# A change to a kernel

A Trainium2 kernel in raw Bass. Each change is traced through the code before it is run; then its result is given, and at the end why.

## The inputs

From the reference program:

~~~python
D_MODEL = 1024
BATCH = 1
SEQ = 1024
DEPTH = 1
CHUNK = 64
Q_BLOCK = 128
HEAD_DIM = 64
N_HEADS_FOX = 8
N_HEADS_DSA = 8
IDX_HEADS = 8
IDX_DIM = 64
TOPK_MAX = 256
ROPE_THETA = 10000.0
N_GROUPS = 4
EXPERTS_PER_GROUP = 8
N_EXPERTS = N_GROUPS * EXPERTS_PER_GROUP
TOP_K_INNER = 2
D_EXPERT = 512
EPS = 1e-6
W_FOX = N_HEADS_FOX * HEAD_DIM
W_DSA = N_HEADS_DSA * HEAD_DIM
IN_SPLITS = (W_FOX, W_FOX, W_FOX, N_HEADS_FOX,
             W_DSA, HEAD_DIM, HEAD_DIM,
             IDX_HEADS * IDX_DIM, IDX_DIM, IDX_HEADS,
             D_MODEL, D_MODEL)
IN_COLS = 3 * W_FOX + N_HEADS_FOX + W_DSA + 2 * HEAD_DIM + IDX_HEADS * IDX_DIM + IDX_DIM + IDX_HEADS + 2 * D_MODEL
POOL_WINDOWS = (2, 4, 8, 16)
POOL_GROUPS = len(POOL_WINDOWS)
POOL_WIDTH = D_MODEL // 2
POOL_GROUP_DIM = POOL_WIDTH // POOL_GROUPS
RNN_WIDTH = D_MODEL
RNN_HEADS = 16
RNN_HEAD_DIM = RNN_WIDTH // RNN_HEADS
RNN_CONV = 4
LRU_C = 8.0
D_FF = 3 * D_MODEL
FFN_CONV = 3
PLE_DIM = 256
N_BRANCH = 2
def setup_inputs(seed=0):
    out = dict(first_inputs(seed))
    for name, value in second_inputs(seed + 1).items():
        if name != "x":
            out[name + "_2"] = value
    return out
def setup_inputs(seed=0):
    import zlib
    import numpy as np
    out = dict(_drawn_inputs(seed))
    spreads = {}
    factors = {'norm1_g': 4.293,
     'b_gate': 8.0,
     'qn_fox': 8.0,
     'kn_fox': 8.0,
     'qn_dsa': 8.0,
     'kn_dsa': 8.0,
     'router_b_grp': 33.189,
     'router_b_exp': 30.842,
     'b_rg_gates_2': 21.748,
     'ffn_conv_b_2': 5.176,
     'g_ple_gate_2': 8.0,
     'g_ple_post_2': 3.818,
     'norm2_g': 3.838,
     'g_mix_pre_2': 2.877,
     'g_mix_post_2': 3.319,
     'pool_scale_2': 3.786,
     'g_ffn_post_2': 3.512}
    for name, (base, spread) in spreads.items():
        noise = np.random.default_rng([zlib.crc32(name.encode()), seed]).standard_normal(out[name].shape)
        drawn = base * np.exp(spread * noise) if base else spread * noise
        out[name] = __import__('jax').numpy.asarray(drawn.astype(out[name].dtype))
    for name, factor in factors.items():
        out[name] = (out[name] * factor).astype(out[name].dtype)
    return out
~~~

## The kernel

This version passes the check below. Parts that the changes do not touch are left out, as marked.

~~~python
from contextlib import ExitStack
import numpy as np
import concourse.bass as bass
from concourse import mybir
F32 = mybir.dt.float32
F32R = mybir.dt.float32r
BF16 = mybir.dt.bfloat16
I32 = mybir.dt.int32
ACT = mybir.ActivationFunctionType
ALU = mybir.AluOpType
AX = mybir.AxisListType
ds = bass.ds
P = 128
D = 1024
T = 1024
KD = D // P
NB = T // P
HALF = 512
# ... lines 19 to 21 left out
EPS = 1e-6
# ... lines 23 to 26 left out
D_FF = 3072
# ... lines 28 to 39 left out
class Chain:
# ... lines 41 to 46 left out
    def count(self, ins):
# ... lines 48 to 74 left out
N0 = {}
_at = 0
for _name, _n in ITEMS:
    N0[_name] = _at
# ... lines 79 to 83 left out
def program(nc, A, out):
    alloc = nc.alloc_sbuf_tensor_at
    sems, suffix = {}, ""
    def S(name):
        if name not in sems:
            sems[name] = nc.alloc_semaphore(name=name + suffix)
        return sems[name]
# ... lines 91 to 100 left out
    o_bh, o_bl, o_c = o_b, o_b + 32768, o_b + 65536
    o_t = place(16384)
    wraw = alloc("wraw", [P, 2, KD, P], F32, offset=o_raw)
    whi = alloc("whi", [P, 2, KD, P], F32R, offset=o_whi)
    wlo = alloc("wlo", [P, 2, KD, P], F32R, offset=o_wlo)
    Ah = alloc("Ah", [P, KD, T], F32R, offset=o_ah)
    Al = alloc("Al", [P, KD, T], F32R, offset=o_al)
    Bh = alloc("Bh", [P, KD, T], F32R, offset=o_bh)
    Bl = alloc("Bl", [P, KD, T], F32R, offset=o_bl)
    C = alloc("C", [P, KD, T], F32, offset=o_c)
    TT = alloc("TT", [P, 4, T], F32, offset=o_t)
    def small(name, shape, dt=F32):
        n = int(np.prod(shape[1:])) * (2 if dt == BF16 else 4)
        return alloc(name, shape, dt, offset=place((n + 31) // 32 * 32))
# ... lines 115 to 117 left out
    meanD = small("meanD", [P, P])
# ... lines 119 to 126 left out
    eps = small("eps", [P, 1])
# ... lines 128 to 130 left out
    one = small("one", [P, 1])
    small_end = at
    def vec(name, j=0, n=1):
        return VEC[:, VCOL[name] + j:VCOL[name] + j + n]
# ... lines 135 to 216 left out
    G12 = alloc("G12", [P, 2, NB, D], F32, offset=o_bl)
    RG = alloc("RG", [P, KD, T], F32, offset=o_bh)
    UP = alloc("UP", [P, 4, T], F32, offset=o_bl)
    bdr = alloc("bdr", [P, 2, 8, P], F32, offset=o_bl + 16384)
    bdh = alloc("bdh", [P, 2, P], F32R, offset=o_bl + 24576)
    bdl = alloc("bdl", [P, 2, P], F32R, offset=o_bl + 25600)
    R3 = RG[:, 7, :]
    pwr = alloc("pwr", [P, 4, P], F32, offset=o_bh + 20480)
    pwh = alloc("pwh", [P, 4, P], F32R, offset=o_bh + 22528)
    pwl = alloc("pwl", [P, 4, P], F32R, offset=o_bh + 24576)
# ... lines 227 to 232 stand in the diff
    X3 = alloc("X3", [P, KD, T], F32, offset=o_al)
    PL = RG
    assert at <= 229344, at
    acc = [nc.alloc_psum_tensor(f"acc{i}", [P, T], F32) for i in range(2)]
    XX = nc.alloc_psum_tensor("XX", [P, T], F32)
    X = [XX[:, i * HALF:(i + 1) * HALF] for i in range(2)]
    Y = nc.alloc_psum_tensor("Y", [P, T], F32)
    dram = lambda name, shape, dt=F32: nc.dram_tensor(name, shape, dt).ap()
    x0T = dram("x0T", [D, T])
    gates1 = dram("gates1", [2 * D, T])
# ... lines 243 to 248 left out
    x3T = dram("x3T", [D, T])
    tiles = lambda t: t.rearrange("(m p) n -> p m n", p=P)
    w_land = [S("w_land0"), S("w_land1")]
    w_lo, w_used = S("w_lo"), S("w_used")
    acc_free = [S("acc_free0"), S("acc_free1")]
# ... lines 254 to 258 left out
    W2 = A["w_in_2"][0].rearrange("(k p) n -> p k n", p=P)
    WPO = A["w_pool_out_2"][0].rearrange("(k p) n -> p k n", p=P)
    WRO = A["w_rg_out_2"][0].rearrange("(k p) n -> p k n", p=P)
    WO = A["w_o_2"][0].rearrange("(k p) n -> p k n", p=P)
    WUP = A["w_up_2"][0].rearrange("(k p) n -> p k n", p=P)
    WDN = A["w_down_2"][0].rearrange("(k p) n -> p k n", p=P)
    WPG = A["w_ple_gate_2"][0].rearrange("(k p) n -> p k n", p=P)
    WPP = A["w_ple_proj_2"][0].rearrange("(k p) n -> p k n", p=P)
    landed = {}
    count = [0, 0]
# ... lines 269 to 275 stand in the diff
    chains = {}
    def chain(e, name):
        if name not in chains:
            chains[name] = Chain(e, S(f"{name}_step"))
        chains[name].e = e
        return chains[name]
    taken = [0, 0]
    def take(r):
        taken[r] += 1
        return taken[r] - 1 or None
    def product_run(pe, n0, n, ih, il, k=KD, k0=0):
        with pe.Fori(0, n // 2) as i:
            for r in range(2):
                product(pe, n0 + 2 * i + r, r, ih, il, k, k0, free=i + taken[r])
        taken[0] += n // 2
        taken[1] += n // 2
    def load(sp, n, r, src, k=KD, m=P, first=False, part=0):
        if not first:
            sp.wait_ge(w_lo, n - 1)
        sp.dma_start(wraw[:, r, 0:k, part:part + m], src).then_inc(w_land[r], 16)
    def load_run(sp, n0, n, src_of, k=KD):
        with sp.Fori(0, n // 2) as i:
            for r in range(2):
                load(sp, n0 + 2 * i + r, r, src_of(2 * i + r), k)
    def split(pool, n, r, land, k=KD, m=P, first=False):
        ch = chain(pool, "pool")
        pool.wait_ge(w_land[r], land)
        if not first:
            pool.wait_ge(w_used, n - 1)
        ch(pool.tensor_tensor(whi[:, r, 0:k, 0:m], wraw[:, r, 0:k, 0:m], one[:, 0:1].unsqueeze(2).broadcast_to([P, k, m]),
                              ALU.mult))
        pool.tensor_tensor(wlo[:, r, 0:k, 0:m], wraw[:, r, 0:k, 0:m], whi[:, r, 0:k, 0:m].bitcast(F32),
                           ALU.subtract).then_inc(w_lo, 1)
    def split_run(pool, n0, n, k=KD):
        ch = chain(pool, "pool")
        with pool.Fori(0, n // 2) as i:
            ch.enter(i, 2)
            for r in range(2):
                split(pool, n0 + 2 * i + r, r, i * 16 + landed[n0 + r], k)
            ch.leave(n // 2)
    def product(pe, n, r, ih, il, k=KD, k0=0, m=P, free=None, ready=None, after=None, ahead=None):
        pe.wait_ge(w_lo, n + 1)
        if free is not None:
            pe.wait_ge(acc_free[r], free)
        for j in range(k):
            if ahead is not None:
                ahead(j)
            if ready is not None:
                pe.wait_ge(ready[0], ready[1] + j + 1)
# ... lines 325 to 332 left out
        last.then_inc(w_used, 1)
# ... lines 334 to 349 left out
    def _(pool):
        ch = chain(pool, "pool")
        for t, v in ((one, 1.0), (eps, EPS), (ident, 0.0), (identb, 0.0), (causb, 0.0), (strict, 1.0), (onesb, 1.0),
                     (meanD, 1.0 / D), (meanH, 0.0)):
            ch(pool.memset(t[:], v))
        ch(pool.memset(meanH[0:HD, 0:HD], 1.0 / HD))
        ch(pool.memset(meanH[HD:P, HD:P], 1.0 / HD))
        for t in (ident, identb):
            ch(pool.affine_select(out=t[:], in_=t[:], compare_op=ALU.not_equal, fill=1.0, base=0,
                                  pattern=[[-1, P]], channel_multiplier=1))
        ch(pool.affine_select(out=causb[:], in_=causb[:], compare_op=ALU.is_ge, fill=NEG, base=0,
                              pattern=[[-1, P]], channel_multiplier=1))
        ch(pool.affine_select(out=strict[:], in_=strict[:], compare_op=ALU.is_gt, fill=0.0, base=0,
                              pattern=[[1, P]], channel_multiplier=-1))
        pool.sem_inc(S("setup"), 1)
    @block.sync
    def _(sp):
# ... lines 367 to 377 left out
        sp.dma_start(fb[:], A["b_fgt"].broadcast_to([P, NH])).then_inc(S("vec_in"), 16)
        sp.dma_start(posi[:], A["positions"].broadcast_to([P, T])).then_inc(S("pos_in"), 16)
# ... lines 380 to 387 left out
        sp.dma_start(tiles(x0T), C[:]).then_inc(S("x0T_st"), 16)
    @block.tensor
    def _(pe):
        pe.wait_ge(S("setup"), 1)
        pe.wait_ge(S("vec_in"), 16 * N_VEC)
        for t, n in enumerate(VROWS):
            last = pe.transpose(X[0][:, t * P:t * P + n], vrows[0:n, t, :], ident[0:n, 0:n])
        last.then_inc(S("setup"), 1)
        pe.wait_ge(S("x_in"), 16 * NB)
        for m in range(KD):
            free = take(m % 2)
            if free is not None:
                pe.wait_ge(acc_free[m % 2], free)
            for b in range(NB):
                last = pe.transpose(acc[m % 2][:, b * P:(b + 1) * P], xrows[:, b, m * P:(m + 1) * P], ident[:])
            last.then_inc(S("xT_ps"), 1)
    @block.scalar
    def _(act):
        ch = chain(act, "act")
        act.wait_ge(S("setup"), 3)
        ch(act.activation(cact[:, 0, :], vec("c", 0, 8), ACT.Sigmoid))
        act.sem_inc(S("setup"), 1)
        for m in range(KD):
            act.wait_ge(S("xT_ps"), m + 1)
            ch(act.activation(C[:, m, :], acc[m % 2][:], ACT.Copy))
            act.sem_inc(acc_free[m % 2], 1)
            act.sem_inc(S("xT_done"), 1)
    @block.vector
    def _(dve):
        ch = chain(dve, "dve")
# ... lines 418 to 431 left out
    LN_EXP = "natural_log_exp_and_others"
    def mean_square(tag, src, tmp, wait, summed=0, on_pe=False):
        @block.scalar
        def _(act):
            ch = chain(act, "act")
            act.preload_act_table_set(LN_EXP)
            for m in range(KD):
                wait(act, m)
                if m >= 2:
                    act.wait_ge(S(tag + "_sum"), m - 1)
                ch(act.activation(tmp[:, m % 2, :], src[:, m, :], ACT.Square))
                act.sem_inc(S(tag + "_sq"), 1)
            root(act, tag, tmp[:, 2, :], (tag + "_sum", KD) if on_pe else (tag + "_mean", 1))
        @block.tensor
        def _(pe):
            if not on_pe:
                pe.wait_ge(S(tag + "_sum"), KD)
            for m in range(KD if on_pe else 1):
                if on_pe:
                    pe.wait_ge(S(tag + "_sq"), m + 1)
                add_mean(pe, tmp[:, m % 2 if on_pe else 2, :], m == 0, m == KD - 1 or not on_pe,
                         tag + ("_sum" if on_pe else "_mean"))
        @block.vector
        def _(dve):
            ch = chain(dve, "dve")
            for m in range(KD if on_pe else summed, KD):
                dve.wait_ge(S(tag + "_sq"), m + 1)
                if m == 0:
                    ch(dve.tensor_copy(tmp[:, 2, :], tmp[:, 0, :]))
                else:
                    ch(dve.tensor_tensor(tmp[:, 2, :], tmp[:, 2, :], tmp[:, m % 2, :], ALU.add))
                dve.sem_inc(S(tag + "_sum"), 1)
            newton_step(dve, ch, tag, tmp[:, 2, :], tmp[:, 3, :])
    def add_mean(pe, squares, first, last, done):
        for h in range(2):
            ins = pe.matmul(Y[:, h * HALF:(h + 1) * HALF], meanD[:], squares[:, h * HALF:(h + 1) * HALF],
                            start=first, stop=last)
        ins.then_inc(S(done), 1)
    def root(act, tag, r, mean_done):
        ch = chain(act, "act")
        act.wait_ge(S(mean_done[0]), mean_done[1])
        ch(act.activation(r, Y[:], ACT.Ln, bias=eps[:]))
        ch(act.activation(r, r, ACT.Exp, scale=-0.5))
        act.sem_inc(S(tag + "_root"), 1)
    def newton_step(dve, ch, tag, r, t, to=None):
        dve.wait_ge(S(tag + "_root"), 1)
# ... lines 478 to 483 stand in the diff
        if dve is not None:
            dve.wait_ge(S(tag + "_hi"), m + 1)
            dve.scalar_tensor_tensor(Al[:, m, :], C[:, m, :], gain(m), Ah[:, m, :].bitcast(F32), ALU.mult, ALU.subtract)\
               .then_inc(S(tag + "_lo"), 1)
    def normed(tag, src, rstd, gain, shift, dh, dl, wait, keep=False):
        @block.vector
        def _(dve):
            ch = chain(dve, "dve")
            def scale(m):
                ch(dve.scalar_tensor_tensor(src[:, m, :], src[:, m, :], gain(m), rstd, ALU.mult, ALU.mult))
                dve.sem_inc(S(tag + "_scaled"), 1)
            def low(m):
                dve.wait_ge(S(tag + "_hi"), m + 1)
                if shift is None or keep:
                    low_part = dve.tensor_tensor(dl[:, m, :], src[:, m, :], dh[:, m, :].bitcast(F32), ALU.subtract)
                else:
                    low_part = dve.scalar_tensor_tensor(dl[:, m, :], src[:, m, :], shift(m), dh[:, m, :].bitcast(F32),
                                                        ALU.add, ALU.subtract)
                low_part.then_inc(S(tag + "_lo"), 1)
            wait(dve)
            scale(0)
            scale(1)
# ... lines 506 to 510 left out
        def _(act):
            for m in range(KD):
                act.wait_ge(S(tag + "_scaled"), m + 1)
                if keep:
                    chain(act, "act")(act.activation(src[:, m, :], src[:, m, :], ACT.Identity, bias=shift(m)))
                if shift is None or keep:
                    high_part = act.activation(dh[:, m, :], src[:, m, :], ACT.Copy)
                else:
                    high_part = act.activation(dh[:, m, :], src[:, m, :], ACT.Identity, bias=shift(m))
                high_part.then_inc(S(tag + "_hi"), 1)
    N1T = alloc("N1T", [P, 4, T], F32, offset=o_bh)
    mean_square("n1", C, N1T, lambda act, m: act.wait_ge(S("xT_done"), m + 1) if m else act.wait_ge(S("xT_ps"), 8),
                on_pe=True)
    @block.tensor
    def _(pe):
        for q in range(2):
            ada_columns(pe, TT[:, 2 + q, :], X[1][:, (1 - q) * 8:(1 - q) * 8 + 8], q + 1)
    def n1_wait(dve):
        dve.wait_ge(S("x0T_st"), 16)
    normed("n1", C, N1T[:, 2, :], lambda m: gm[:, 0, m:m + 1], lambda m: MOD[:, m:m + 1], Ah, Al, n1_wait)
# ... lines 531 to 534 left out
    def swap_halves(act, dst, src, done):
        for q in range(4):
            act.dma_start(dst[32 * q:32 * q + 32, :], src[32 * (q ^ 1):32 * (q ^ 1) + 32, :]).then_inc(done, 16)
# ... lines 538 to 553 left out
    DOTS_FROM = 4
    def dots_after(tile):
        first = max(0, 2 * (KD * tile - DOTS_FROM))
# ... lines 557 to 586 left out
    def _(pool):
        for n in range(Q0 + 12):
            split(pool, n, n % 2, landed[n], m=HD + 16 if n == 5 else P, first=n < 2)
    @block.tensor
    def _(pe):
# ... lines 592 to 595 left out
        def mean_of(src, bank, done):
# ... lines 597 to 599 left out
            last.then_inc(S(done), 1)
# ... lines 601 to 659 left out
    def _(act):
        ch = chain(act, "act")
        def out_of(n, *parts):
            act.wait_ge(w_used, n + 1)
            for dst, src, func, kw in parts:
                ch(act.activation(dst, src, func, **kw))
            act.sem_inc(acc_free[n % 2], 1)
# ... lines 667 to 690 left out
        rows = Y[:].rearrange("p (b n) -> p b n", b=NB)
# ... lines 692 to 716 left out
        def gate(j):
            act.wait_ge(w_used, G0 + j + 1)
# ... lines 719 to 721 left out
            act.sem_inc(acc_free[j % 2], 1)
            act.sem_inc(S("gate_done"), 1)
        def count_above(i):
            act.wait_ge(S("mid"), i + 1)
            for b in BY_ACT:
                ch(act.activation(junk_act[:, 0:SCW[b]], SCb[b], ACT.Sign, bias=bs[:, 2, b - 2:b - 1],
                                  scale=-1.0, accum_out=bs[:, 3, b - 2:b - 1]))
# ... lines 729 to 783 left out
    def _(dve):
        ch = chain(dve, "dve")
# ... lines 786 to 807 left out
        z, e, l, t, fz, before = (FZ[:, k, :, :] for k in (0, 1, 2, 3, 4, 5))
# ... lines 809 to 834 left out
        lo, goal, half_mid, above_hi = (X[1][:, 8 * k:8 * k + 6] for k in range(4))
        low, high, mid, cnt, need, hi, few, many = (bs[:, k, 0:6] for k in range(8))
# ... lines 837 to 909 left out
    def _(sp):
        sp.wait_ge(S("nF_st"), 16)
        sp.wait_ge(w_used, N0["qkd"] + 12)
        def forget_sums(j):
            if j >= 2:
                sp.wait_ge(S("s_max"), 2 * NB * (j - 1))
            for h in (2 * j, 2 * j + 1):
                sp.dma_start(nFb[h % 4][:], nFd[h:h + 1, :].broadcast_to([P, T])).then_inc(S("nF_in"), 16)
# ... lines 918 to 927 left out
    def _(pe):
        def scores(u):
            kind, j, b = units[u]
            for e in range(2):
                pe.wait_ge(acc_free[e], take(e))
# ... lines 933 to 986 left out
    def _(dve):
        ch = chain(dve, "dve")
        def biased(s):
# ... lines 990 to 996 left out
            bias = nFb[(2 * j + s % 2) % 4][:, 0:w] if kind == "fox" else SCb[b]
            ch(dve.tensor_tensor_reduce(Pb[s % 6][:, 0:w], acc[s % 2][:, 0:w], bias, -SCALE, 3e38, ALU.add, ALU.min,
                                        nmax(s)))
            dve.sem_inc(acc_free[s % 2], 1)
# ... lines 1001 to 1031 left out
    def _(act):
        ch = chain(act, "act")
# ... lines 1034 to 1038 left out
        def turned(s):
            if s >= 4:
                act.wait_ge(S("pv"), s // 2 - 1)
            for i, (c, n) in enumerate(groups[s]):
                g = g0[s] + i
                act.wait_ge(S("p_turned"), g + 1)
                act.activation(PT[s % 4][:, c:c + n, :], X[g % 2][:, 0:n * P].rearrange("p (a b) -> p a b", b=P),
                               ACT.Copy).then_inc(S("pt_ready"), 1)
        def out_of_bank(u):
# ... lines 1048 to 1051 left out
            act.activation(dst[:, j, cols], Y[:, cols], ACT.Copy).then_inc(S("o_out"), 1)
# ... lines 1053 to 1065 left out
        for j in range(8):
            src = OF if j < 4 else OD
            act.activation(Ah[:, j, :], src[:, j % 4, :], ACT.Copy).then_inc(S("o_hi"), 1)
    @block.vector
    def _(dve):
        ch = chain(dve, "dve")
        for j in range(8):
            dve.wait_ge(S("o_hi"), 8 if j == 4 else j + 1)
            src = OF if j < 4 else OD
            ch(dve.tensor_tensor(Al[:, j, :], src[:, j % 4, :], Ah[:, j, :].bitcast(F32), ALU.subtract))
            dve.sem_inc(S("o_lo"), 1)
    @block.sync
    def _(sp):
# ... lines 1079 to 1082 left out
        def gate_pair(m, r):
            for g in range(2):
                sp.dma_start(TT[:, 2 * r + g, :], gates1[ds(m * P + g * D, P), :]).then_inc(S(f"gate_in{r}"), 16)
# ... lines 1086 to 1095 left out
        sp.dma_start(C[:], tiles(x0T)).then_inc(S("x0T_in"), 16)
        def x1_out(m):
# ... lines 1098 to 1100 left out
            sp.dma_start(x1T[m * P:(m + 1) * P, :], C[:, m, :]).then_inc(S("x1T_st"), 16)
        for m in range(KD):
            load(sp, N0["wout"] + m, m % 2, WOUT[:, :, m * P:(m + 1) * P])
            if m == 2:
# ... lines 1105 to 1107 left out
                sp.dma_start(rbias[:, 0:N_GRP], A["router_b_grp"].broadcast_to([P, N_GRP])).then_inc(S("rt_in"), 16)
                sp.dma_start(rbias[:, N_GRP:], A["router_b_exp"].broadcast_to([P, N_EXP])).then_inc(S("rt_in"), 16)
            if m >= 3:
                x1_out(m - 3)
        for m in range(KD - 3, KD):
            x1_out(m)
            if m == KD - 2:
                sp.wait_ge(w_used, N0["wout"] + 8)
                sp.dma_start(rI[:], A["from_end"].broadcast_to([P, N_EXP])).then_inc(S("rt2_in"), 16)
                sp.dma_start(rTk[:], A["result_row"]).then_inc(S("rt2_in"), 16)
                sp.dma_start(rNo[:], A["no_row"].broadcast_to([P, P])).then_inc(S("rt2_in"), 16)
    @block.gpsimd
    def _(pool):
        split_run(pool, N0["proj"], 16, k=4)
        split_run(pool, N0["wout"], 8)
# ... lines 1123 to 1161 left out
    def _(dve):
        ch = chain(dve, "dve")
        with dve.Fori(0, 4) as i:
            ch.enter(i, 8)
            for r in range(2):
                m = 2 * i + r
                dve.wait_ge(S(f"gate_in{r}"), i * 32 + 32)
                for g in range(2):
                    dve.wait_ge(w_used, 2 * m + N0["proj"] + g + 1)
                    ch(dve.tensor_tensor(TT[:, 2 * r + g, :], TT[:, 2 * r + g, :], acc[g][:], ALU.mult))
                    dve.sem_inc(acc_free[g], 1)
# ... lines 1173 to 1205 left out
        ch = chain(act, "act")
# ... lines 1207 to 1267 left out
        ch = chain(act, "act")
# ... lines 1269 to 1273 left out
        ch(act.activation(root2, root2, ACT.Exp, scale=-0.5))
# ... lines 1275 to 1283 left out
    def _(dve):
        ch = chain(dve, "dve")
# ... lines 1286 to 1296 left out
        def scaled_row(b):
            dve.wait_ge(S("h2_turned"), b + 1)
            ch(dve.scalar_tensor_tensor(hrow[:, b, :], acc[b % 2][:], root2[:, b:b + 1], SHROW[:], ALU.mult, ALU.add))
            dve.sem_inc(acc_free[b % 2], 1)
# ... lines 1301 to 1308 left out
        top, first, gap, p2, norm, gw = (rS[:, k, :] for k in range(6))
# ... lines 1310 to 1333 left out
        number, taken_by, after, before = (rNt[:, k, :] for k in range(4))
# ... lines 1335 to 1395 left out
    def _(sp):
# ... lines 1397 to 1428 left out
        sp.dma_start(RG[:], tiles(x1T)).then_inc(S("x1T_in"), 16)
# ... lines 1430 to 1512 left out
    def _(act):
# ... lines 1514 to 1518 left out
        def rows_hi(s):
            act.wait_ge(S("x_turned"), s + 1)
            turned_rows(lambda k, src: act.activation(XTh[:, k, :], src, ACT.Copy).then_inc(S("x_hi"), 1))
        def high_up(s, q, first=False):
# ... lines 1523 to 1525 left out
            act.activation(mhi[:, q, :], mraw[:, q, :], ACT.Copy).then_inc(S("up_hi"), 1)
        def high_down(s, j):
            act.wait_ge(S(f"m_land{UPS + j}"), s * 16 + 16)
            act.wait_ge(S("down_used"), s * 4 + j + 1)
            act.activation(mhi[:, UPS + j, :], mraw[:, UPS + j, :], ACT.Copy).then_inc(S("down_hi"), 1)
        def result(s):
            act.wait_ge(S("down_used"), s * 4 + 8)
            act.wait_ge(S("ys_free"), s + 1)
            act.activation(YO[:], acc[1][:], ACT.Copy).then_inc(S("y_out"), 1)
        def slot(s, first=False, last=False):
# ... lines 1536 to 1539 left out
            act.activation(SG[:], acc[0][:, 0:FE], ACT.Silu).then_inc(S("silu"), 1)
# ... lines 1541 to 1546 left out
            act.activation(HTh[:], Y[:, 0:HALF].rearrange("p (m n) -> p m n", m=4), ACT.Copy).then_inc(S("h_hi"), 1)
# ... lines 1548 to 1552 left out
        slot(0, first=True)
        with act.Fori(1, end) as s:
            slot(s)
        slot(end, last=True)
# ... lines 1557 to 1560 left out
    def _(dve):
# ... lines 1562 to 1575 left out
        def place(s):
            dve.wait_ge(S("ys_free"), s + 1)
            dve.tensor_copy(IDD[:], DST[:, ds(s, 1)]).then_inc(S("slot_dst"), 1)
# ... lines 1579 to 1586 left out
        def slot(s, first=False, last=False):
# ... lines 1588 to 1591 left out
            dve.tensor_tensor(Hm[:], SG[:], acc[0][:, FE:], ALU.mult).then_inc(S("hidden"), 1)
            rows_lo(s + 1)
            if not last:
                dve.wait_ge(S("xs_in"), s * 16 + 32)
                dve.tensor_copy(IDC[:], IDX[:, ds(s + 2, 1)]).then_inc(S("slot_rows"), 1)
# ... lines 1597 to 1601 left out
            dve.tensor_tensor(HTl[:], Y[:, 0:HALF].rearrange("p (m n) -> p m n", m=4), HTh[:].bitcast(F32),
                              ALU.subtract).then_inc(S("h_lo"), 1)
        end = last_slot(dve)
        slot(0, first=True)
        with dve.Fori(1, end) as s:
            slot(s)
        slot(end, last=True)
        place(end)
    def sum_rows(dve, b):
        ch = chain(dve, "dve")
# ... lines 1612 to 1617 left out
    def _(sp):
        sp.wait_ge(S("experts_done"), 1)
        for b in range(NB):
            sp.dma_start(G12[:, :, b, :], ys.rearrange("(k b p) n -> b p k n", k=2, p=P)[b]).then_inc(S(f"y_in{b}"), 16)
    @block.vector
    def _(dve):
        for b in range(3):
            sum_rows(dve, b)
    stage.close()
    lasting = [n for n in sems if n.startswith(("w_", "acc_free", "y_in")) or n in ("x1T_in", "y_sum", "act_step", "dve_step", "pool_step")]
# ... lines 1628 to 1631 left out
    block = stage.enter_context(nc.Block())
    turn_banks = (acc[1], XX)
    gain3 = lambda m: vec("g_mix_pre_2", m)
    def raw_out(act, g):
        act.wait_ge(w_used, N0["pool"] + g + 1)
        chain(act, "act")(act.activation(UP[:, g, :], acc[g % 2][:], ACT.Copy))
        act.sem_inc(acc_free[g % 2], 1)
        act.sem_inc(S("u_out"), 1)
    @block.sync
    def _(sp):
# ... lines 1642 to 1644 left out
        for m in range(KD):
            sp.wait_ge(S("x2_done"), m + 1)
            sp.dma_start(x2T[m * P:(m + 1) * P, :], C[:, m, :]).then_inc(S("x2T_st"), 16)
        sp.dma_start(pfix[:].rearrange("p g n -> p (g n)"), A["pool_fix"].broadcast_to([P, 64])).then_inc(S("fix_in"), 16)
# ... lines 1649 to 1659 left out
    def _(pool):
        ch = chain(pool, "pool")
        for j in range(4):
            split(pool, N0["pool"] + j, j % 2, landed[N0["pool"] + j])
            if j == 1:
                pool.wait_ge(S("y_turned"), KD)
                ch(pool.memset(bdr[:], 0.0))
                pool.sem_inc(S("bd_zero"), 1)
        split_run(pool, N0["rx"], 8)
        pool.wait_ge(S("pw_in"), 16)
        ch(pool.tensor_tensor(pwh[:], pwr[:], one[:, 0:1].unsqueeze(2).broadcast_to([P, 4, P]), ALU.mult))
        ch(pool.tensor_tensor(pwl[:], pwr[:], pwh[:].bitcast(F32), ALU.subtract))
        pool.sem_inc(S("pw_split"), 1)
        split_run(pool, N0["g2"], 16)
        split_run(pool, N0["rg"], 8)
# ... lines 1675 to 1693 left out
    def _(act):
        ch = chain(act, "act")
        act.preload_act_table_set(LN_EXP)
        for m in range(KD):
            act.wait_ge(S("x2_done"), m + 1)
            split_rows("n3", m, act=act, gain=gain3)
        for m in range(KD):
            if m >= 2:
                act.wait_ge(S("n3_sum"), m - 1)
            act.activation(TT[:, m % 2, :], C[:, m, :], ACT.Square).then_inc(S("n3_sq"), 1)
        for g in range(2):
            raw_out(act, g)
        root(act, "n3", R3, ("n3_mean", 1))
        for g in range(2, 4):
            raw_out(act, g)
    @block.vector
    def _(dve):
        ch = chain(dve, "dve")
# ... lines 1712 to 1768 left out
    def _(act):
        ch = chain(act, "act")
# ... lines 1771 to 1777 left out
        def gate_tile(j, r):
            act.wait_ge(S("gate_raw"), 2 * j + r + 1)
            ch(act.activation(TT[:, 2 + r, :], TT[:, 2 + r, :], ACT.Sigmoid))
            act.dma_start(gates2[ds(j * 2 * P + r * P, P), :], TT[:, 2 + r, :]).then_inc(S(f"gates2_st{r}"), 16)
# ... lines 1782 to 1803 left out
            act.sem_inc(S("mult"), 1)
# ... lines 1805 to 1812 left out
        for j in range(KD):
            if j < 4:
                act.wait_ge(S("pooled"), j + 1)
                act.activation(Bl2[:, j, :], UP[:, j, :], ACT.Copy).then_inc(S("d_hi"), 1)
# ... lines 1817 to 1820 left out
            act.activation(Bh[:, j, :], C[:, j, :], ACT.Copy).then_inc(S("lru_hi"), 1)
    @block.vector
    def _(dve):
        ch = chain(dve, "dve")
# ... lines 1825 to 1866 left out
        for j in range(8):
            r = j % 2
            dve.wait_ge(w_used, N0["rx"] + j + 1)
            x, u = C[:, j, :], TT[:, 2 + r, :]
            ch(dve.tensor_tensor(u, acc[r][:], R3, ALU.mult))
            dve.sem_inc(acc_free[r], 1)
# ... lines 1873 to 1882 left out
        def gate_raw(j, r):
            dve.wait_ge(w_used, 2 * j + N0["g2"] + r + 1)
            dve.wait_ge(S(f"gates2_st{r}"), j * 16 + 16)
            ch(dve.tensor_tensor(TT[:, 2 + r, :], acc[r][:], R3, ALU.mult))
            dve.sem_inc(acc_free[r], 1)
# ... lines 1888 to 1921 left out
        for j in range(KD):
            u = TT[:, j % 2, :]
            dve.wait_ge(w_used, N0["rg"] + j + 1)
            ch(dve.tensor_tensor(u, acc[j % 2][:], R3, ALU.mult))
            dve.sem_inc(acc_free[j % 2], 1)
# ... lines 1927 to 1932 left out
            if j < 4:
                dve.wait_ge(S("d_hi"), j + 1)
                ch(dve.tensor_tensor(Bl[:, j, :], UP[:, j, :], Bl2[:, j, :].bitcast(F32), ALU.subtract))
                dve.sem_inc(S("d_lo"), 1)
            dve.wait_ge(S("lru_hi"), j + 1)
            ch(dve.tensor_tensor(Cl[:, j, :], C[:, j, :], Bh[:, j, :].bitcast(F32), ALU.subtract))
            dve.sem_inc(S("lru_lo"), 1)
    @block.sync
    def _(sp):
        def weights(m):
            load(sp, 2 * m + N0["mix"], 0, WPO[:, :, ds(m * P, P)], k=4)
            load(sp, 2 * m + N0["mix"] + 1, 1, WRO[:, :, ds(m * P, P)])
        def gate_pair(m, r):
            for g in range(2):
                sp.dma_start(TT[:, 2 * r + g, :], gates2[ds(m * P + g * D, P), :]).then_inc(S(f"gate_in{r}"), 16)
        for m in range(2):
            weights(m)
        sp.wait_ge(S("lru_lo"), KD)
        for r in range(2):
            sp.wait_ge(S(f"gates2_st{r}"), 16 * 9)
        for m in range(2):
            gate_pair(m, m)
        with sp.Fori(1, 4) as i:
            for r in range(2):
# ... lines 1957 to 1963 stand in the diff
    @block.gpsimd
    def _(pool):
        ch = chain(pool, "pool")
        with pool.Fori(0, 8) as i:
            ch.enter(i, 2)
# ... lines 1969 to 1975 stand in the diff
        product(pe, N0["mix"], 0, Bl, Bl2, 4, free=take(0))
        product(pe, N0["mix"] + 1, 1, Bh, Cl, free=take(1), ready=(S("lru_lo"), 0))
        with pe.Fori(0, 7) as m:
            product(pe, 2 * m + N0["mix"] + 2, 0, Bl, Bl2, 4, free=m + taken[0])
            product(pe, 2 * m + N0["mix"] + 3, 1, Bh, Cl, free=m + taken[1])
        taken[0] += 7
# ... lines 1982 to 1988 stand in the diff
        with dve.Fori(0, 4) as i:
            ch.enter(i, 8)
            for r in range(2):
                m = 2 * i + r
                dve.wait_ge(S(f"gate_in{r}"), i * 32 + 32)
                for g in range(2):
                    dve.wait_ge(w_used, 2 * m + N0["mix"] + g + 1)
                    ch(dve.tensor_tensor(TT[:, 2 * r + g, :], TT[:, 2 * r + g, :], acc[g][:], ALU.mult))
                    dve.sem_inc(acc_free[g], 1)
                ch(dve.tensor_tensor(TT[:, 2 * r, :], TT[:, 2 * r, :], TT[:, 2 * r + 1, :], ALU.add))
                dve.sem_inc(S("merge_sum"), 1)
                dve.wait_ge(S("merge_hi"), m + 1)
                ch(dve.tensor_tensor(row(Al, m), TT[:, 2 * r, :], row(Ah, m).bitcast(F32), ALU.subtract))
                dve.sem_inc(S("merged"), 1)
            ch.leave(4)
    @block.scalar
    def _(act):
        ch = chain(act, "act")
        with act.Fori(0, 4) as i:
            for r in range(2):
# ... lines 2009 to 2061 stand in the diff
        n0 = N0[f"ffn{c}"]
        @block.sync
        def _(sp):
            with sp.Fori(0 if c else 1, 8) as j:
                for r in range(2):
                    load(sp, n0 + 2 * j + r, r, WUP[:, :, ds(j * P + (c * D + r * D_FF), P)])
            if c < CH - 1:
                load_run(sp, n0 + 16, 8, lambda m: WDN[:, c * KD:(c + 1) * KD, ds(m * P, P)])
            else:
                for m in range(KD):
                    load(sp, n0 + 16 + m, m % 2, WDN[:, c * KD:(c + 1) * KD, m * P:(m + 1) * P])
                    if m == 1:
                        sp.wait_ge(w_used, n0 + 16)
                        sp.dma_start(PR[:], A["p_2"][0, 0].rearrange("(b p) n -> p b n", p=P)).then_inc(S("p_in"), 16)
                    for b in ((), (), (), (0, 1), (2, 3), (4, 5), (6,), (7,))[m]:
                        sp.dma_start(X3[:, b, :], x3T[b * P:(b + 1) * P, :]).then_inc(S("x3T_in"), 16)
                for t in range(2):
                    sp.wait_ge(w_lo, N0["plep"] + t - 1)
                    sp.dma_start(wraw[:, t, :, :].rearrange("p (k m) n -> p k (m n)", k=2),
                                 WPP[:, :, t * HALF:(t + 1) * HALF]).then_inc(w_land[t], 16)
# ... lines 2082 to 2092 stand in the diff
            product(pe, n0 + 16, 0, Bh, Bl, free=take(0), ready=(S("hid_lo"), 8 * c))
            if c == CH - 1:
                pe.wait_ge(S("p_in"), 16)
                for k in range(2):
                    for b in range(NB):
                        last = pe.transpose(p_banks[k][:, b * P:(b + 1) * P], PR[:, b, k * P:(k + 1) * P], ident[:])
                    last.then_inc(S("p_turned"), 1)
            product(pe, n0 + 17, 1, Bh, Bl, free=take(1))
            product_run(pe, n0 + 18, 6, Bh, Bl)
        @block.vector
        def _(dve):
            ch = chain(dve, "dve")
            if c == 0:
                newton_step(dve, ch, "n5", R5, TT[:, 2, :])
            with dve.Fori(0, 4) as i:
                ch.enter(i, 14)
                for r in range(2):
                    j = 2 * i + r
                    g, u = TT[:, 2 * r, :], TT[:, 1, :]
                    dve.wait_ge(w_used, 2 * j + n0 + 1)
                    ch(dve.tensor_tensor(u, acc[0][:], R5, ALU.mult))
                    dve.sem_inc(acc_free[0], 1)
# ... lines 2115 to 2121 left out
                    dve.wait_ge(w_used, 2 * j + n0 + 2)
                    ch(dve.tensor_tensor(u, acc[1][:], R5, ALU.mult))
                    dve.sem_inc(acc_free[1], 1)
# ... lines 2125 to 2131 left out
            if c == 0:
                dve.wait_ge(S("x3T_st"), 16 * KD)
            if c < CH - 1:
                with dve.Fori(0, 4) as i:
                    ch.enter(i, 2)
                    for r in range(2):
                        m = 2 * i + r
                        dve.wait_ge(w_used, m + n0 + 17)
# ... lines 2140 to 2143 left out
                        dve.sem_inc(acc_free[r], 1)
                    ch.leave(4)
            else:
                for m in range(KD):
                    dve.wait_ge(w_used, m + n0 + 17)
                    ch(dve.tensor_tensor(C[:, m, :], acc[m % 2][:], C[:, m, :], ALU.add))
                    dve.sem_inc(acc_free[m % 2], 1)
# ... lines 2151 to 2164 left out
        def _(act):
            ch = chain(act, "act")
            with act.Fori(0, 4) as i:
                ch.enter(i, 2)
                for r in range(2):
                    j = 2 * i + r
                    act.wait_ge(S("conv"), j + 8 * c + 1)
                    ch(act.activation(TT[:, 2 * r, :], TT[:, 2 * r, :], ACT.Gelu_apprx_tanh))
                    act.sem_inc(S("gelu"), 1)
                    act.wait_ge(S("hid"), j + 8 * c + 1)
                    act.activation(row(Bh, j), TT[:, 2 * r, :], ACT.Copy).then_inc(S("hid_hi"), 1)
                ch.leave(4)
# ... lines 2177 to 2183 left out
    def _(pool):
        split(pool, N0["plep"], 0, landed[N0["plep"]])
        pool.wait_ge(S("n6_sum"), KD)
        split(pool, N0["plep"] + 1, 1, landed[N0["plep"] + 1])
        split_run(pool, N0["pleg"], 8)
    @block.tensor
    def _(pe):
        def square_mean(j):
            pe.wait_ge(S("n7_sq"), j + 1)
            add_mean(pe, TT[:, j % 2, :], j == 0, j == KD - 1, "n7_sum")
        def turn(m):
            pe.wait_ge(S("result"), m + 1)
# ... lines 2196 to 2200 left out
        def embedded(m):
            t, i = m // 4, m % 4
            if i == 0:
                pe.wait_ge(w_lo, N0["plep"] + t + 1)
            pe.wait_ge(acc_free[m % 2], take(m % 2))
# ... lines 2206 to 2211 left out
            last.then_inc(S("embedded") if i < 3 else w_used, 1)
# ... lines 2213 to 2230 left out
    def _(act):
        ch = chain(act, "act")
        for k in range(2):
            act.wait_ge(S("p_turned"), k + 1)
            act.activation(pTh[:, k, :], p_banks[k][:], ACT.Copy).then_inc(S("p_hi"), 1)
        act.preload_act_table_set(LN_EXP)
        for m in range(KD):
# ... lines 2238 to 2240 left out
            act.activation(TT[:, m % 2, :], C[:, m, :], ACT.Square).then_inc(S("n6_sq"), 1)
        def plep_out(m):
            if m % 4 == 3:
                act.wait_ge(w_used, N0["plep"] + m // 4 + 1)
# ... lines 2245 to 2247 left out
            act.sem_inc(acc_free[m % 2], 1)
# ... lines 2249 to 2253 left out
        for m in range(KD):
# ... lines 2255 to 2260 left out
            act.activation(TT[:, m % 2, :], C[:, m, :], ACT.Square).then_inc(S("n7_sq"), 1)
# ... lines 2262 to 2280 left out
    def _(dve):
        ch = chain(dve, "dve")
# ... lines 2283 to 2298 left out
        def gate_raw(m):
            dve.wait_ge(w_used, N0["pleg"] + m + 1)
            ch(dve.tensor_tensor(TT[:, m % 3, :], acc[m % 2][:], R7, ALU.mult))
            dve.sem_inc(acc_free[m % 2], 1)
# ... lines 2303 to 2305 left out
        def result(m):
# ... lines 2307 to 2309 left out
            dve.sem_inc(S("result"), 1)
# ... lines 2311 to 2338 left out
    def _(sp):
        for m in range(KD):
            sp.wait_ge(S("out_row"), m + 1)
            sp.dma_start(OUT[:, :, m * P:(m + 1) * P], rows_out(m).rearrange("p (b n) -> p b n", b=NB))\
              .then_inc(S(f"out_st{m % 4}"), 16)
        for r in range(4):
            sp.wait_ge(S(f"out_st{r}"), 32)
# ... lines 2346 to 2356 left out
def routing_constants():
    rows = np.arange(2 * T, dtype=np.int32).reshape(NB, P, 2).transpose(1, 2, 0).copy()
# ... lines 2359 to 2377 left out
~~~

## The check

Each version is built for the chip and then run in the instruction-level simulator with its race detector on. The run must end, and the outputs must be finite and agree with the reference within bounds. A version can fail by a data race, a semaphore race, a deadlock, NaN or inf, wrong values, a read of memory that it has not written, or a refusal by the build. The simulator fills memory that was never written with NaN and refuses most reads of bytes that still belong to an earlier tile.

## Change 1, to the kernel above

~~~diff
--- before.py
+++ after.py
@@ -227,6 +227,9 @@
     Bl2 = alloc("Bl2", [P, 4, T], F32R, offset=o_bl + 16384)
     Cl = alloc("Cl", [P, KD, T], F32R, offset=o_c)
     BG = alloc("BG", [P, KD, T], F32, offset=o_bl)
+    uph = alloc("uph", [P, 2, KD, P], F32R, offset=o_bl)
+    upl = alloc("upl", [P, 2, KD, P], F32R, offset=o_bl + 8192)
+    upr = alloc("upr", [P, 2, KD, P], F32, offset=o_bl + 16384)
     PR = alloc("PR", [P, NB, 256], F32, offset=o_ah)
     pTh = alloc("pTh", [P, 2, T], F32R, offset=o_ah + 16384)
     pTl = alloc("pTl", [P, 2, T], F32R, offset=o_ah + 24576)
@@ -269,7 +272,7 @@
     for name, n in ITEMS:
         for j in range(n):
             i = N0[name] + j
-            count[i % 2] += 16 * {"keys": 2, "dviwfl": 3}.get(name, 1)
+            count[i % 2] += 16 * {"keys": 2, "dviwfl": 3}.get(name, 0 if name == "ffn0" and j < 2 else 1)
             landed[i] = count[i % 2]
     stage = ExitStack()
     block = stage.enter_context(nc.Block())
@@ -478,6 +481,41 @@
         ch(dve.scalar_tensor_tensor(t, r, -0.5, r, ALU.mult, ALU.mult))
         ch(dve.scalar_tensor_tensor(t, Y[:], EPS, t, ALU.add, ALU.mult))
         ch(dve.scalar_tensor_tensor(r if to is None else to, t, 1.5, r, ALU.add, ALU.mult))
+    def tokens(h):
+        return slice(h * HALF, (h + 1) * HALF)
+    def product_half(pe, r, h, ih, il, done, ready=None, after=None, hi=whi, lo=wlo):
+        for j in range(KD):
+            if ready is not None:
+                pe.wait_ge(ready[0], ready[1] + j + 1)
+            o = acc[r][:, tokens(h)]
+            pe.matmul(o, hi[:, r, j, :], ih[:, j, tokens(h)], start=(j == 0), stop=False)
+            pe.matmul(o, hi[:, r, j, :], il[:, j, tokens(h)], start=False, stop=False)
+            last = pe.matmul(o, lo[:, r, j, :], ih[:, j, tokens(h)], start=False, stop=(j == KD - 1))
+            if after is not None and j < KD - 1:
+                after(j)
+        last.then_inc(done, 1)
+        if after is not None:
+            after(KD - 1)
+    def mean_half(pe, h, squares, first, last, done):
+        pe.matmul(Y[:, tokens(h)], meanD[:], squares[:, tokens(h)], start=first, stop=last).then_inc(done, 1)
+    def root_half(act, tag, r, h, mean):
+        ch = chain(act, "act")
+        act.wait_ge(S(tag + "_mean"), mean)
+        ch(act.activation(r[:, tokens(h)], Y[:, tokens(h)], ACT.Ln, bias=eps[:]))
+        ch(act.activation(r[:, tokens(h)], r[:, tokens(h)], ACT.Exp, scale=-0.5))
+        act.sem_inc(S(tag + "_root"), 1)
+    def newton_half(dve, ch, tag, r, t, h):
+        r, t, y = r[:, tokens(h)], t[:, tokens(h)], Y[:, tokens(h)]
+        dve.wait_ge(S(tag + "_root"), h + 1)
+        ch(dve.scalar_tensor_tensor(t, r, -0.5, r, ALU.mult, ALU.mult))
+        ch(dve.scalar_tensor_tensor(t, y, EPS, t, ALU.add, ALU.mult))
+        ch(dve.scalar_tensor_tensor(r, t, 1.5, r, ALU.add, ALU.mult))
+    def high_half(act, tag, m, h, gain):
+        act.activation(Ah[:, m, tokens(h)], C[:, m, tokens(h)], ACT.Copy, scale=gain(m)).then_inc(S(tag + "_hi"), 1)
+    def low_half(dve, tag, m, h, gain):
+        dve.wait_ge(S(tag + "_hi"), KD * h + m + 1)
+        dve.scalar_tensor_tensor(Al[:, m, tokens(h)], C[:, m, tokens(h)], gain(m), Ah[:, m, tokens(h)].bitcast(F32),
+                                 ALU.mult, ALU.subtract).then_inc(S(tag + "_lo"), 1)
     def split_rows(tag, m, act=None, dve=None, gain=None):
         if act is not None:
             act.activation(Ah[:, m, :], C[:, m, :], ACT.Copy, scale=gain(m)).then_inc(S(tag + "_hi"), 1)
@@ -1957,7 +1995,10 @@
                 weights(2 * i + r)
                 sp.wait_ge(S("merged"), 2 * i + r - 1)
                 gate_pair(2 * i + r, r)
-        load_run(sp, N0["wo"], 8, lambda m: WO[:, :, ds(m * P, P)])
+        load_run(sp, N0["wo"], 4, lambda m: WO[:, :, ds(m * P, P)])
+        for r in range(2):
+            sp.dma_start(upr[:, r, :, :], WUP[:, :, r * D_FF:r * D_FF + P]).then_inc(S("up_in"), 16)
+        load_run(sp, N0["wo"] + 4, 4, lambda m: WO[:, :, ds(m * P + HALF, P)])
         sp.wait_ge(w_used, N0["mix"] + 16)
         sp.wait_ge(S("x2T_st"), 16 * KD)
         sp.dma_start(RG[:], tiles(x2T)).then_inc(S("x2T_in"), 16)
@@ -1969,7 +2010,22 @@
             for r in range(2):
                 split(pool, N0["mix"] + 2 * i + r, r, i * 16 + landed[N0["mix"] + r], (4, 8)[r])
             ch.leave(8)
-        split_run(pool, N0["wo"], 8)
+        split_run(pool, N0["wo"], 4)
+        def first_up(r):
+            pool.wait_ge(S("up_in"), 32)
+            ch(pool.tensor_tensor(uph[:, r, :, :], upr[:, r, :, :], one[:, 0:1].unsqueeze(2).broadcast_to([P, KD, P]), ALU.mult))
+            ch(pool.tensor_tensor(upl[:, r, :, :], upr[:, r, :, :], uph[:, r, :, :].bitcast(F32), ALU.subtract))
+        for m in range(4, 8):
+            if m < 6:
+                first_up(m - 4)
+            split(pool, N0["wo"] + m, m % 2, landed[N0["wo"] + m])
+        pool.wait_ge(w_lo, N0["wo"] + 8)
+        pool.sem_inc(w_lo, 2)
+    def squares_mean(pe, h):
+        pe.wait_ge(S("n4_sum"), 7 + h)
+        mean_half(pe, h, TT[:, 2, :], True, False, S("n4_mean"))
+        pe.wait_ge(S("n4_sq7"), h + 1)
+        mean_half(pe, h, TT[:, 1, :], False, True, S("n4_mean"))
     @block.tensor
     def _(pe):
         pe.wait_ge(S("py_lo"), 4)
@@ -1982,7 +2038,17 @@
         taken[1] += 7
         product(pe, N0["wo"], 0, Ah, Al, free=take(0), ready=(S("merged"), 0))
         product(pe, N0["wo"] + 1, 1, Ah, Al, free=take(1))
-        product_run(pe, N0["wo"] + 2, 6, Ah, Al)
+        product_run(pe, N0["wo"] + 2, 4, Ah, Al)
+        def mean4(j):
+            if j == 1:
+                squares_mean(pe, 0)
+        for r in range(2):
+            pe.wait_ge(w_lo, N0["wo"] + 7 + r)
+            pe.wait_ge(acc_free[r], take(r))
+            product_half(pe, r, 0, Ah, Al, S("wo_half"))
+        product_half(pe, 0, 1, Ah, Al, w_used, after=mean4)
+        product_half(pe, 1, 1, Ah, Al, w_used)
+        squares_mean(pe, 1)
     @block.vector
     def _(dve):
         ch = chain(dve, "dve")
@@ -2009,53 +2075,102 @@
                 m = 2 * i + r
                 act.wait_ge(S("merge_sum"), m + 1)
                 act.activation(row(Ah, m), TT[:, 2 * r, :], ACT.Copy).then_inc(S("merge_hi"), 1)
-    def after_product(tag, n0, gain, residual_in, stored, result, *split):
-        def copied(act, m):
-            act.wait_ge(w_used, n0 + m + 1)
-            ch = chain(act, "act")
+    gain5 = lambda m: vec("g_ffn_pre_2", m)
+    R4, R5 = TT[:, 2, :], TT[:, 3, :]
+    @block.scalar
+    def _(act):
+        ch = chain(act, "act")
+        act.preload_act_table_set(LN_EXP)
+        for m in range(6):
+            act.wait_ge(w_used, N0["wo"] + m + 1)
             ch(act.activation(C[:, m, :], acc[m % 2][:], ACT.Copy))
             act.sem_inc(acc_free[m % 2], 1)
-        mean_square(tag, C, TT, copied)
-        finish(tag, gain, residual_in, stored, result, *split)
-    def finish(tag, gain, residual_in, stored, result, next_weights, split_as=None, split_gain=None):
-        @block.vector
-        def _(dve):
-            ch = chain(dve, "dve")
-            dve.wait_ge(S(residual_in), 16)
+            if m >= 2:
+                act.wait_ge(S("n4_sum"), m - 1)
+            act.activation(TT[:, m % 2, :], C[:, m, :], ACT.Square).then_inc(S("n4_sq"), 1)
+        def last_pair(h):
+            if h == 0:
+                act.wait_ge(S("wo_half"), 1)
+                act.wait_ge(S("n4_sum"), 5)
+            else:
+                act.wait_ge(w_used, N0["wo"] + 7)
+            act.activation(TT[:, 0, tokens(h)], acc[0][:, tokens(h)], ACT.Square).then_inc(S("n4_sq"), 1)
+            ch(act.activation(C[:, 6, tokens(h)], acc[0][:, tokens(h)], ACT.Copy))
+            if h == 0:
+                act.wait_ge(S("wo_half"), 2)
+                act.wait_ge(S("n4_sum"), 6)
+            else:
+                act.sem_inc(acc_free[0], 1)
+                act.wait_ge(w_used, N0["wo"] + 8)
+            act.activation(TT[:, 1, tokens(h)], acc[1][:, tokens(h)], ACT.Square).then_inc(S("n4_sq7"), 1)
+            ch(act.activation(C[:, 7, tokens(h)], acc[1][:, tokens(h)], ACT.Copy))
+            act.sem_inc(S("wo_out"), 1)
+            if h == 1:
+                act.sem_inc(acc_free[1], 1)
+        def rows5(h):
+            for m in range(KD):
+                act.wait_ge(S("n4_added"), KD * h + m + 1)
+                high_half(act, "n5", m, h, gain5)
+                if m >= 2:
+                    act.wait_ge(S("n5_sum"), KD * h + m - 1)
+                act.activation(TT[:, m % 2, tokens(h)], C[:, m, tokens(h)], ACT.Square).then_inc(S("n5_sq"), 1)
+        last_pair(0)
+        root_half(act, "n4", R4, 0, 2)
+        last_pair(1)
+        root_half(act, "n4", R4, 1, 4)
+        rows5(0)
+        rows5(1)
+        root(act, "n5", R5, ("n5_sum", 2 * KD))
+    @block.vector
+    def _(dve):
+        ch = chain(dve, "dve")
+        for m in range(6):
+            dve.wait_ge(S("n4_sq"), m + 1)
+            if m == 0:
+                ch(dve.tensor_copy(TT[:, 2, :], TT[:, 0, :]))
+            else:
+                ch(dve.tensor_tensor(TT[:, 2, :], TT[:, 2, :], TT[:, m % 2, :], ALU.add))
+            dve.sem_inc(S("n4_sum"), 1)
+        def seventh(h):
+            dve.wait_ge(S("n4_sq"), 7 + h)
+            ch(dve.tensor_tensor(TT[:, 2, tokens(h)], TT[:, 2, tokens(h)], TT[:, 0, tokens(h)], ALU.add))
+            dve.sem_inc(S("n4_sum"), 1)
+        def rows(h):
+            newton_half(dve, ch, "n4", R4, TT[:, 3, :], h)
+            dve.wait_ge(S("wo_out"), h + 1)
             for m in range(KD + 1):
                 if m < KD:
-                    ch(dve.scalar_tensor_tensor(C[:, m, :], C[:, m, :], vec(gain, m), TT[:, 2, :], ALU.mult, ALU.mult))
-                    ch(dve.tensor_tensor(C[:, m, :], C[:, m, :], RG[:, m, :], ALU.add))
-                    dve.sem_inc(S(tag + "_added"), 1)
-                if m and split_as:
-                    split_rows(split_as, m - 1, dve=dve, gain=split_gain)
-        @block.sync
-        def _(sp):
-            next_weights(sp)
-            for m in range(KD):
-                sp.wait_ge(S(tag + "_added"), m + 1)
-                sp.dma_start(result[m * P:(m + 1) * P, :], C[:, m, :]).then_inc(S(stored), 16)
-    def first_up(sp):
-        for r in range(2):
-            load(sp, N0["ffn0"] + r, r, WUP[:, :, r * D_FF:r * D_FF + P])
-    after_product("n4", N0["wo"], "g_mix_post_2", "x2T_in", "x3T_st", x3T, first_up, "n5", lambda m: vec("g_ffn_pre_2", m))
-    gain5 = lambda m: vec("g_ffn_pre_2", m)
-    R5 = TT[:, 3, :]
-    @block.scalar
-    def _(act):
+                    c = C[:, m, tokens(h)]
+                    ch(dve.scalar_tensor_tensor(c, c, vec("g_mix_post_2", m), R4[:, tokens(h)], ALU.mult, ALU.mult))
+                    ch(dve.tensor_tensor(c, c, RG[:, m, tokens(h)], ALU.add))
+                    dve.sem_inc(S("n4_added"), 1)
+                    if h == 0 and m == 1:
+                        seventh(1)
+                if m:
+                    low_half(dve, "n5", m - 1, h, gain5)
+        seventh(0)
+        dve.wait_ge(S("x2T_in"), 16)
+        rows(0)
+        rows(1)
+    @block.sync
+    def _(sp):
         for m in range(KD):
-            act.wait_ge(S("n4_added"), m + 1)
-            split_rows("n5", m, act=act, gain=gain5)
-            if m >= 2:
-                act.wait_ge(S("n5_sum"), m - 1)
-            act.activation(TT[:, m % 2, :], C[:, m, :], ACT.Square).then_inc(S("n5_sq"), 1)
-        root(act, "n5", R5, ("n5_sum", KD))
+            sp.wait_ge(S("n4_added"), KD + m + 1)
+            sp.dma_start(x3T[m * P:(m + 1) * P, :], C[:, m, :]).then_inc(S("x3T_st"), 16)
     @block.tensor
     def _(pe):
-        def after(j):
-            pe.wait_ge(S("n5_sq"), j + 1)
-            add_mean(pe, TT[:, j % 2, :], j == 0, j == KD - 1, "n5_sum")
-        product(pe, N0["ffn0"], 0, Ah, Al, free=take(0), ready=(S("n5_lo"), 0), after=after)
+        def square_mean(h):
+            def after(j):
+                pe.wait_ge(S("n5_sq"), KD * h + j + 1)
+                mean_half(pe, h, TT[:, j % 2, :], j == 0, j == KD - 1, S("n5_sum"))
+            return after
+        for h in range(2):
+            for r in range(2):
+                if h == 0:
+                    pe.wait_ge(w_lo, N0["ffn0"] + r + 1)
+                    pe.wait_ge(acc_free[r], take(r))
+                product_half(pe, r, h, Ah, Al, w_used if h else S("up_half"),
+                             (S("n5_lo"), KD * h) if r == 0 else None, None if r else square_mean(h), uph, upl)
     CH = D_FF // D
     p_banks = (XX, Y)
     for c in range(CH):
@@ -2082,11 +2197,10 @@
                 load_run(sp, N0["pleg"], 8, lambda m: WPG[:, :, ds(m * P, P)])
         @block.gpsimd
         def _(pool):
-            split_run(pool, n0, 24)
+            split_run(pool, n0 + (0 if c else 2), 24 if c else 22)
         @block.tensor
         def _(pe):
             if c == 0:
-                product(pe, n0 + 1, 1, Ah, Al, free=take(1))
                 product_run(pe, n0 + 2, 14, Ah, Al)
             else:
                 product_run(pe, n0, 16, Ah, Al)
~~~

### Trace

1. Hunks in order.
 - Allocations: `uph`, `upl` and `upr`, at `o_bl`, +8192 and +16384.
 - `landed`: the first two items of ffn0 stop counting on `w_land`.
 - New half-width helpers use acc, Y, Ah, Al and C, in token halves of 512.
 - SP: the wo load is split 4+4, with two `up_in` DMAs between.
 - Pool: `first_up` runs before the splits of wo+4 and wo+5, then `sem_inc(w_lo, 2)`.
 - PE: wo+6 and wo+7 run in halves, with `squares_mean` into Y.
 - ACT, DVE and SP: n4 and n5 are rewritten by halves; `after_product` and `finish` go.
 - PE: ffn0 items 0 and 1 run in halves from `uph`/`upl`.
 - ffn0's pool run starts at n0+2 with 22 items, and the old second product is removed.

2. Sizes. `[P, 2, KD, P]` in 4-byte elements is 2·8·128·4 = 8192 bytes per partition. The three tensors cover `o_bl`..+24576, inside the 32768 bytes of Bl, so SBUF does not grow. They lie on Bl tiles 0 to 3 and on Bl2 tiles 0 and 1, both read by the mix products. Can the `upr` DMA land while mix still reads Bl2? The last load before it is wo+3, which waits `w_lo` ≥ wo+2, so split wo+1 is done. That split waited `w_used` ≥ wo, and wo is mix+16 by the packing of the items, so every mix product has completed. The ordering is by semaphores throughout, and the DMA is safe. `uph` and `upl` are written still later, after split wo+3 waited `w_used` ≥ wo+2.

3. Who overwrites `uph` next? Hidden rows go into Bh and Bl in the ffn0 loop. Row 0 needs `dve.wait_ge(w_used, 2 * j + n0 + 2)`, which means both ffn0 products have finished at h=1. The x2T rows in RG on Bh are read by DVE only in `rows`, before that loop. Closed.

4. Pool counts. `first_up(0)` waits `up_in` ≥ 32, both DMAs. Each write goes through `ch`, the chain used elsewhere for dependent steps such as `pwh` then `pwl`. The Chain body is mostly left out, but its use as a completion wait is consistent. Splits wo+4..wo+7 use `landed[N0["wo"] + m]`. The wait `w_lo` ≥ wo+8 orders the plain increment behind the last split's increment, giving ffn0+2. The increment itself is a sequencer instruction, which the Trainium skill's PSUM page says is no completion signal for engine work. Here the preceding wait and the chain supply completion.

5. Loads. SP's ffn loop starts at j=1: n=n0+2 waits `w_lo` ≥ n0+1 and n0+3 waits n0+2, both met after the increment of 2. `landed[n0+2]` is one load past the last wo load, since items 0 and 1 add 0. `split_run(pool, n0 + 2, 22)` matches 14 remaining up tiles and 8 down tiles. Its first split waits `w_used` ≥ n0+1, supplied by ffn0 item 0. Loads wo+4..7 use columns `m * P + HALF`, m=0..3, so 512 to 1023 are covered.

6. PE in wo. Products 0 to 5 are full width. Then `acc_free[r]` is waited through `take(r)` once each. ACT supplies three increments per bank pair for m=0..5, and the fourth in `last_pair(1)`. Order: (0,h0) gives wo_half=1, (1,h0) gives 2, (0,h1) gives w_used wo+7, (1,h1) gives wo+8. acc is 1024 fp32, two banks, so each half is one bank. ACT reading h0 while PE writes h1 touches different banks, which the Trainium skill's PSUM page calls clean.

7. Does `mean4` stall PE for ever? At j=1 of (0,h1) PE waits n4_sum ≥ 7 and n4_sq7 ≥ 1. DVE gives six sums, then `seventh(0)` on n4_sq ≥ 7. ACT gives that seventh square after wo_half ≥ 1 and n4_sum ≥ 5, and n4_sq7 after wo_half ≥ 2 and n4_sum ≥ 6. Both wo_half increments belong to matmuls issued before the stall. No cycle. TT0 and TT1 are rewritten only after sums 5 and 6 have read them.

8. Second half. `root_half` 0 waits n4_mean ≥ 2, both matmuls of h0, then overwrites TT2's h0 half, which PE has finished reading. `last_pair(1)` waits wo+7, gives n4_sq=8, then wo+8 and n4_sq7=2. `root_half` 1 needs n4_mean=4, so PE needs n4_sum=8 from `seventh(1)`. That sits in `rows(0)` at m=1. Is anything before it dependent on ACT past `root_half` 1? The first `low_half` needs n5_hi ≥ 1, which comes from `rows5(0)` after `root_half` 1. In iteration m=1 the line `seventh(1)` precedes `if m: low_half`, and m=0 has no low part. No deadlock. The sum is tiles 0..6 in TT2 plus tile 7 in TT1: all eight.

9. C and accumulators. `rows(0)` waits wo_out ≥ 1 for tiles 6 and 7. Tiles 0..5 were covered by n4_sq ≥ 6, the squares that read them. For h=1 it waits wo_out ≥ 2. Could ffn0 overwrite acc while a Square still reads it? PE waits n4_sum 8 (hence n4_sq 8) and n4_sq7 2 in `squares_mean(1)`, and acc_free for the copies. Closed.

10. Ah and Al. `rows5(0)` writes Ah h0 after ACT waited n4_mean=4 and w_used wo+8, so all wo reads of Ah and Al are done. Al is written behind n5_hi.

11. n5 loop. m=0 needs n4_added 1; m=2 needs n5_sum 1, from PE after n5_lo 1, which DVE gives at iteration 1; m=7 needs n5_sum 6. At h=1, m=2 needs n5_sum 9, the first h1 mean; m=7 needs 14. The first two h1 squares go to columns 512..1023 of TT0 and TT1; their n4 readers were waited for through n4_mean 4. PE at (1,h0) has n5_lo 8 from the preceding product. `root` waits 16 = 2·KD, the exact number of means.

12. Y. The n5 h0 group starts after n5_sq ≥ 1, behind n4_added 1, behind the chained `newton_half` 0 that read Y h0. The h1 start is behind n4_added 9, after `newton_half` 1. While DVE reads Y h0, PE may write Y h1, another bank. Interleaved acc groups are in other banks too, so no `start` clears another's bits. R5 on TT3 is written after DVE's last use of TT3 as scratch, by n4_added 16.

13. Stores and ffn entry. x3T rows wait n4_added KD+m+1, so both halves are present; DVE changes C later only behind x3T_st 16·KD. ffn0's DVE loop reuses TT0 and TT1 after n5_root, itself after n5_sum 16. `newton_step` still has its n5_root. Operands are legal: PE writes 512 fp32 to one bank, the new DVE ops take at most one PSUM input, and Pool touches SBUF only. Five new semaphores (up_in, up_half, wo_half, wo_out, n4_sq7) are added; the total is not visible.

14. Forecast. No fault was found. The riskiest accesses are the `upr` DMA over Bl2, closed by load wo+3's wait on `w_lo`, and the DVE/ACT/PE loop around `seventh(1)`, closed by its place before the first `low_half`. The remaining risk lies in left-out lines, such as another user of the removed helpers. The change should pass.

Verdict before the run: it passes the check (chance of passing: 85 in 100).

### Result

The version passed the check.

## Why change 1 passed

A near version failed with a semaphore race:

~~~text
SemaphoreRace: PE (I-15516) waits for semaphore $102 w_lo >= 122, which can be met by Pool (I-15086) (incremented it to 122) and also by Pool (I-15087) (incremented it to 124): on hardware the wait may pass after either.
~~~

From that version to this one:

~~~diff
--- before.py
+++ after.py
@@ -2020,4 +2020,5 @@
                 first_up(m - 4)
             split(pool, N0["wo"] + m, m % 2, landed[N0["wo"] + m])
+        pool.wait_ge(w_lo, N0["wo"] + 8)
         pool.sem_inc(w_lo, 2)
     def squares_mean(pe, h):
~~~

The place most likely to break was the handover of `w_lo` on Pool. The last `split` ends in a `tensor_tensor` with `.then_inc(w_lo, 1)`, an engine instruction; the plain `pool.sem_inc(w_lo, 2)` follows it. `pool.wait_ge(w_lo, N0["wo"] + 8)` stands between and holds the plain increment until the last split's has arrived.

The near version lacks only that line. Its message says PE waits for `w_lo >= 122`, which Pool I-15086 (to 122) or Pool I-15087 (to 124) can meet. The step of 2 from 122 to 124 fits `sem_inc(w_lo, 2)`, the only printed increment of `w_lo` by 2, so 122 is `N0["wo"] + 8` and the waiter likely PE's `pe.wait_ge(w_lo, N0["wo"] + 7 + r)` at r=1. Without the wait, the 2 could land before the last `wlo` write has finished, and PE could read an unfinished tile.

The deciding rule is the message's: one wait must not be met by either of two unordered increments. The PSUM skill page gives the hardware reason: a sequencer-only instruction waits for earlier ones to be dispatched, not completed.

The trace in hindsight. The forecast was right. Step 4 decided it: the `w_lo` wait "orders the plain increment behind the last split's increment". Step 14 ranks other accesses as riskiest and leaves this one out, though the near version failed there.

Step 12 is false in "While DVE reads Y h0, PE may write Y h1": `squares_mean(pe, 1)` waits for `n4_sum` 8, which DVE gives in `seventh(1)`, after the chained `newton_half` 0 has read Y h0. The overlap that can occur is the other one, PE writing the last n5 means to Y h0 while `newton_half` 1 reads Y h1; these are also two banks, so the conclusion stands.

Step 4 rested on the left-out Chain body, and step 2 on the left-out ITEMS for "wo is mix+16". The pass settles the doubt in step 14 about removed helpers, as far as the build and this run go, and the semaphore total in step 13.

To carry over. When a plain semaphore increment on an engine's queue follows an engine instruction that increments the same semaphore on completion, check that a wait that proves that completion, or an explicit drain, stands between them, or that the plain increment is ordered after every wait that counts the completion but not the plain increment.
